# A change to a kernel

A Trainium2 kernel in raw Bass for eight cores. Each change is traced through the code before it is run; then its result is given, and at the end why.

## The inputs

From the reference program:

~~~python
D_MODEL = 1024
BATCH = 16
SEQ = 256
DEPTH = 1
DEC_BATCH = 4
DEC_SEQ = 1024
PAST_LEN = 256
GRID_W = 64
HEAD_DIM = 64
N_Q_HEADS = 8
N_KV_HEADS = 2
GQA_GROUP = N_Q_HEADS // N_KV_HEADS
Q_W = N_Q_HEADS * HEAD_DIM
KV_W = N_KV_HEADS * HEAD_DIM
LRU_W = 512
LRU_BLOCKS = 8
LRU_BW = LRU_W // LRU_BLOCKS
LRU_C = 8.0
CONV_W = 4
MIX_W = Q_W + LRU_W
IN_W = Q_W + 2 * KV_W + 2 * LRU_W
D_FF = 4 * D_MODEL
WINDOW = 128
BLK = 128
ROT_HALF = HEAD_DIM // 2
N_FREQ = ROT_HALF // 2
ROPE_THETA = 10000.0
NORM_EPS = 1e-6
NEG_INF = -1e30
def setup_inputs(seed: int = 0) -> dict:
    key = jax.random.key(seed)
    ks = jax.random.split(key, 32)
    n = jax.random.normal
    f32 = jnp.float32
    u = jax.random.uniform(ks[20], (DEPTH, 2, LRU_W), f32, minval=0.9, maxval=0.999)
    s = u ** (1.0 / LRU_C)
    lam = jnp.log(s) - jnp.log1p(-s)
    return {
        "x_prompt": n(ks[0], (BATCH, SEQ, D_MODEL), f32),
        "x_sample": n(ks[1], (DEC_BATCH, DEC_SEQ, D_MODEL), f32),
        "c": n(ks[2], (DEC_BATCH, D_MODEL), f32),
        "cache_k": n(ks[3], (DEC_BATCH, DEPTH, PAST_LEN, N_KV_HEADS, HEAD_DIM), f32),
        "cache_v": n(ks[4], (DEC_BATCH, DEPTH, PAST_LEN, N_KV_HEADS, HEAD_DIM), f32),
        "state_lru": n(ks[5], (DEC_BATCH, DEPTH, 2, LRU_W), f32),
        "c_ctx": n(ks[6], (D_MODEL,), f32),
        "mod_w": n(ks[7], (DEPTH, D_MODEL, 6 * D_MODEL), f32) * (0.5 * D_MODEL ** -0.5),
        "mod_b": n(ks[8], (DEPTH, 6 * D_MODEL), f32) * 0.02,
        "g_pre_mix": 1.0 + 0.05 * n(ks[9], (DEPTH, D_MODEL), f32),
        "g_post_mix": 1.0 + 0.05 * n(ks[10], (DEPTH, D_MODEL), f32),
        "g_pre_mlp": 1.0 + 0.05 * n(ks[11], (DEPTH, D_MODEL), f32),
        "g_post_mlp": 1.0 + 0.05 * n(ks[12], (DEPTH, D_MODEL), f32),
        "w_in": n(ks[13], (DEPTH, D_MODEL, IN_W), f32) * D_MODEL ** -0.5,
        "w_out": n(ks[14], (DEPTH, MIX_W, D_MODEL), f32) * MIX_W ** -0.5,
        "attn_sink": 0.5 * n(ks[15], (DEPTH, N_Q_HEADS), f32),
        "conv_w": n(ks[16], (DEPTH, CONV_W, LRU_W), f32) * CONV_W ** -0.5,
        "conv_b": 0.02 * n(ks[17], (DEPTH, LRU_W), f32),
        "lru_w_r": n(ks[18], (DEPTH, 2, LRU_BLOCKS, LRU_BW, LRU_BW), f32) * LRU_BW ** -0.5,
        "lru_b_r": 0.02 * n(ks[19], (DEPTH, 2, LRU_W), f32),
        "lru_w_i": n(ks[21], (DEPTH, 2, LRU_BLOCKS, LRU_BW, LRU_BW), f32) * LRU_BW ** -0.5,
        "lru_b_i": 0.02 * n(ks[22], (DEPTH, 2, LRU_W), f32),
        "lru_lam": lam,
        "mlp_w_up": n(ks[23], (DEPTH, D_MODEL, D_FF), f32) * D_MODEL ** -0.5,
        "mlp_w_down": n(ks[24], (DEPTH, D_FF, D_MODEL), f32) * D_FF ** -0.5,
    }
~~~

## The kernel

This version passes the check below. Parts that the changes do not touch are left out, as marked.

~~~python
import numpy as np
from contextlib import ExitStack
import concourse.bass as bass
import concourse.mybir as mybir
from concourse.bass_utils import run_bass_kernel_spmd
F32 = mybir.dt.float32
BF16 = mybir.dt.bfloat16
AF = mybir.ActivationFunctionType
ALU = mybir.AluOpType
D = 1024
NT = 1024
NTT = 8
DFF = 4096
V_CONVW = 0
V_CONVB = 16
V_BR = 20
V_BI = 28
V_LAM = 36
V_H0 = 44
V_FLAG = 52
V_CTXB = 53
V_C1 = 54
V_MB = 64
V_GP = 80
NVEC = 88
V_HC1 = 88
V_HBR = 96
V_HBI = 104
NVEC2 = 112
MOD = {4: ("gate", 0), 5: ("gate", 1), 6: ("shift", 0), 7: ("shift", 1), 8: ("scale", 0), 9: ("scale", 1), 10: ("gate", 0), 11: ("gate", 1)}
MOD_BUF = [0, 1, 2, 3, 4, 5, 6, 5, 6, 5, 6, 5]
MODW_USE = [1, 1, 1, 1, 1, 1, 1, 2, 2, 3, 3, 4]
MB_IDX = {4: 0, 5: 1, 8: 2, 9: 3, 10: 4, 11: 5}
UNITS = []
for _i in range(8):
# ... lines 36 to 40 left out
NU = len(UNITS)
FIRST = [min(k for k, u in enumerate(UNITS) if u[0] == m) for m in range(16)]
LAST = [max(k for k, u in enumerate(UNITS) if u[0] == m) for m in range(16)]
NPT = 10
PV_AT = {LAST[m] + 2 + c: (m, c) for m in range(16) for c in range(4)}
NORM_AT = {LAST[m] + 7: m for m in range(16)}
MIXT_AT = {LAST[2 * i + 1] + 9: i for i in range(8)}
MIXC_AT = {LAST[2 * i + 1] + 10: i for i in range(8)}
NSTEP = NU + 12
LRU_AT = {"gate0": 0, "gate1": 2, "gate2": 4, "gate3": 6, "a": 8, "a2": 9, "sqrt": 11, "ux": 12, "u": 14, "scan0": 16, "scan1": 18, "sum": 19,
          "lx0": 1, "lx1": 5, "edges": 7, "conv0": 8, "tap0": 10, "tap1": 13, "tap2": 17, "xcb": 18}
STEPS = [[] for _ in range(NSTEP)]
# ... lines 53 to 56 left out
                STEPS[20 * (_c - 1) + 4 + _off].append((_what, _c + 1))
        else:
            STEPS[20 * (_c - 1) + 4 + _off].append((_what, _c))
RP_AT = {1: 5, 3: 6, 5: 7, 7: 8, 9: 9}
MOD_AT = {6: 4, 10: 5, 22: 6, 28: 7, 36: 8, 42: 9, 50: 10, 56: 11}
PRE = [("lx", n) for n in range(4)] + [("lg", m) for m in range(4)]
for _m in range(4, 8):
    PRE += [("gate", 2 * _m - 8), ("gate", 2 * _m - 7), ("lg", _m)]
PRE += [("rp", j) for j in range(5)] + [("kv", t) for t in range(8)]
GEN = []
for _t in range(NSTEP):
    for _what, _c in STEPS[_t]:
        if _what[:4] == "gate":
            GEN += [("gate", 8 * _c + 2 * int(_what[4])), ("gate", 8 * _c + 2 * int(_what[4]) + 1)]
        if _what in ("lx0", "lx1"):
            GEN.append(("lx", 2 * _c + int(_what[2])))
    if _t in RP_AT:
        GEN.append(("rp", RP_AT[_t]))
    if _t in MOD_AT:
        GEN.append(("mod", MOD_AT[_t]))
BANK = {use: k % 8 for k, use in enumerate(PRE)}
BANK.update({use: 6 + k % 2 for k, use in enumerate(GEN)})
BEFORE = {b: a for a, b in zip(PRE, PRE[8:])}
BEFORE.update({b: a for a, b in zip(GEN, GEN[2:])})
UPS = [(4 * pc + cc, th) for pc in range(8) for th in range(2) for cc in range(4)]
def build():
    nc = bass.Bass("TRN2", target_bir_lowering=False)
    def din(name, shape, dt=F32):
        return nc.dram_tensor(name, list(shape), dt, kind="ExternalInput").ap()
    def dout(name, shape, dt=F32):
        return nc.dram_tensor(name, list(shape), dt, kind="ExternalOutput").ap()
# ... lines 88 to 95 left out
    wlg_d = din("w_lg_p", [128, 8 * 512])
# ... lines 97 to 107 left out
    gatew_d = din("gatew", [128, 16 * 128])
# ... lines 109 to 112 left out
    x1s_d = nc.dram_tensor("x1_scratch", [NT, D], F32).ap()
    cv_src = cv_d.rearrange("(b p) n -> p b n", p=128)
    with ExitStack() as stack:
        def sb(name, shape, dt):
            return stack.enter_context(nc.sbuf_tensor(name, list(shape), dt))
        def sem(name):
            return stack.enter_context(nc.semaphore(name))
        def sems(name, n):
            return [sem("%s%d" % (name, i)) for i in range(n)]
        XA = sb("XA", [128, 16384], F32)
        XB = sb("XB", [128, 16384], F32)
        RC = sb("RC", [128, 8, 1024], BF16)
        RD = sb("RD", [128, 8, 1024], BF16)
        RF = sb("RF", [128, 4, 1024], F32)
        STG = sb("STG", [128, 4, 1024], F32)
        HB = sb("HB", [128, 2, 1024], BF16)
        ident = sb("identb", [128, 128], BF16)
        identf = sb("identf", [128, 128], F32)
        gatew = sb("gatew_s", [128, 16, 128], BF16)
# ... lines 132 to 139 left out
        DEN = sb("den", [128, 2, 4], F32)
        RI = sb("ri", [128, 2, 4], F32)
        FS = sb("FS", [128, 32], F32)
        PS = [stack.enter_context(nc.psum_tensor("ps%d" % i, [128, 1024], F32)) for i in range(4)]
        def bank(b):
            return PS[b // 2][:, (b % 2) * 512:(b % 2) * 512 + 512]
        def carve(region, off_b, nbytes, dt, pattern=None, **kw):
            ap = region[:, off_b // 4:(off_b + nbytes) // 4]
            if dt != F32:
                ap = ap.bitcast(dt)
            if pattern:
                ap = ap.rearrange(pattern, **kw)
            return ap
        wlx = carve(XA, 0, 8192, BF16, "p (k n) -> p k n", k=8)
        wlg = carve(XA, 8192, 8192, BF16, "p (k n) -> p k n", k=8)
# ... lines 155 to 161 left out
        MBR = [MBR0[:, :], carve(XA, 63488, 2048, F32)]
        actT = XA[:, :].bitcast(BF16).rearrange("p (c n) -> p c n", c=32)
        LXB = [carve(XB, i * 4160, 4144, F32, "p (s n) -> p s n", s=4) for i in range(2)]
        XC = [carve(XB, 8320, 4096, F32), STG[:, 3, :]]
        XCB = [carve(XB, 12416, 2048, BF16), HB[:, 0, :]]
# ... lines 167 to 169 left out
        HS = [carve(XB, 26752 + i * 4096, 4096, F32) for i in range(2)]
        GLG = carve(XB, 34944, 8192, BF16, "p (c n) -> p c n", c=4)
        kT = carve(XB, 43136, 2560, BF16)
        V = carve(XB, 45696, 2600, BF16, "p (b g n) -> p b g n", b=10, g=2)
        KVS = [carve(XB, 48320 + 1024 * t, 1024, F32) for t in range(8)]
        RPC = [carve(XA, 8192 + 4096 * i, 2048, F32) for i in range(2)] + [carve(XA, 28672, 2048, F32)]
        RPS = [carve(XA, 10240 + 4096 * i, 2048, F32) for i in range(2)] + [carve(XA, 30720, 2048, F32)]
        PT = [carve(XB, 56512 + 1024 * i, 1024, BF16) for i in range(8)] + [carve(XA, 59904 + 1024 * i, 1024, BF16) for i in range(2)]
        wdn = XB[:, :].bitcast(BF16).rearrange("p (c n) -> p c n", c=32)
        RDH = [RD[:, 4 * i:4 * i + 4, :].rearrange("p a n -> p (a n)") for i in range(2)]
        A32 = carve(XA, 32768, 8192, BF16)
        A48 = carve(XA, 49152, 8192, BF16)
        STG23 = STG[:, 2:4, :].bitcast(BF16).rearrange("p a n -> p (a n)")
        MODW = [carve(XB, i * 8192, 8192, BF16) for i in range(4)] + [RDH[0], A32, A48]
        hT = RC
        h2T = RC
        mixT = RD
        XS = [STG[:, i, :] for i in range(4)] + [RF[:, i, :] for i in range(4)]
        WUP = [A48, A32, STG23, RDH[0], RDH[1], STG23, RDH[0], RDH[1]]
        gg1, gs2, shift2, gg2 = (RF[:, i, :] for i in range(4))
        MOD_DST = {4: gg1, 5: gg1, 6: shift2, 7: shift2, 8: gs2, 9: gs2, 10: gg2, 11: gg2}
        ckst = HB[:, 0, :].bitcast(F32)
        X1 = [carve(XA, 4096 * t, 4096, F32) for t in range(4)] + [carve(XB, 49152 + 4096 * t, 4096, F32) for t in range(4)]
        ET = [carve(XA, 40960 + 4096 * t, 4096, F32) for t in range(2)]
        EU = [STG[:, 0, :], STG[:, 1, :]]
        RL = [STG[:, i // 2, (i % 2) * 512:(i % 2) * 512 + 512] for i in range(4)]
        EJ = carve(XA, 57344, 2048, BF16)
        MIXS = [HB[:, 1, 512 * i:512 * i + 512] for i in range(2)]
        FST = HB[:, 1, :].bitcast(F32)[0:32, 0:128]
        fl = vecs[:, V_FLAG:V_FLAG + 1]
        def vcol(n):
            return vecs[:, n:n + 1]
        d_vecs, d_cvs, d_ident, d_identf, d_sinks, d_rope = (sem(n) for n in ("d_vecs", "d_cvs", "d_ident", "d_identf", "d_sinks", "d_rope"))
        d_masks, d_gatew, d_wkv, d_wq, d_wlx, d_wlg, d_wout, d_cv, d_ck = (sem(n) for n in ("d_masks", "d_gatew", "d_wkv", "d_wq", "d_wlx", "d_wlg", "d_wout", "d_cv", "d_ck"))
        d_modw, d_gb, d_mbr = sems("d_modw", 7), sem("d_gb"), sems("d_mbr", 2)
        d_xa, d_kvo, d_xe, d_x1s = sems("d_xa", 2), sem("d_kvo"), sems("d_xe", 2), sems("d_x1s", 8)
        d_wup, d_wdn, d_xg, d_y = sems("d_wup", 8), sem("d_wdn"), sems("d_xg", 2), sems("d_y", 2)
        d_nst = sem("d_nst")
        silu_ok, silub_ok, gemc_ok, modc_ok, gemv_ok, modadd, mod_ok = (sem(n) for n in ("silu_ok", "silub_ok", "gemc_ok", "modc_ok", "gemv_ok", "modadd", "mod_ok"))
        lam_ok, vec_ok, sinke_ok, vones_ok, ckt_ok, kctx_ok = (sem(n) for n in ("lam_ok", "vec_ok", "sinke_ok", "vones_ok", "ckt_ok", "kctx_ok"))
        a_sq, a_ln, a_rstd, a_xs, a_tr, a_hTa, a_hTd = (sem(n) for n in ("a_sq", "a_ln", "a_rstd", "a_xs", "a_tr", "a_hTa", "a_hTd"))
        kv_mm, kv_cp, v_cp, rp_mm, rp_rd, rp_s, rp_out, lg_mm, glg_ok = (sem(n) for n in ("kv_mm", "kv_cp", "v_cp", "rp_mm", "rp_rd", "rp_s", "rp_out", "lg_mm", "glg_ok"))
        s_ok, p_ok, pv_ok, den_ok, rec_ok, mixa_ok, mixt_ok, mixc_ok = (sem(n) for n in ("s_ok", "p_ok", "pv_ok", "den_ok", "rec_ok", "mixa_ok", "mixt_ok", "mixc_ok"))
        lx_mm, lx_cp, lx_edge, conv0, conv, xcb_ok, gate_mm, tanh_ok, aexp, a2_ok, sqrt_ok, usx_ok, u_ok, hs_ok, fs_ok, hsum, mixl_ok, lx_edge2 = (
            sem(n) for n in ("lx_mm", "lx_cp", "lx_edge", "conv0", "conv", "xcb_ok", "gate_mm", "tanh_ok", "aexp", "a2_ok", "sqrt_ok", "usx_ok", "u_ok", "hs_ok", "fs_ok", "hsum", "mixl_ok", "lx_edge2"))
# ... lines 215 to 218 left out
        def pe_gemc(pe, n):
            pe.wait_ge(d_modw[n], 16)
            wt = MODW[n].rearrange("p (k n) -> p k n", k=8)
            for j in range(4):
                for k in range(8):
                    ins = pe.matmul(bank(7)[:, 4 * n + j:4 * n + j + 1], lhsT=wt[:, k, j * 128:(j + 1) * 128], rhs=siluT[:, k:k + 1], start=k == 0, stop=k == 7)
            ins.then_inc(gemc_ok, 1)
        def pe_gemv(pe, n, b):
            pe.wait_ge(d_modw[MOD_BUF[n]], 16 * MODW_USE[n])
            wt = MODW[MOD_BUF[n]].rearrange("p (k n) -> p k n", k=8)
            for k in range(8):
                ins = pe.matmul(bank(b), lhsT=siluB[:, k, :], rhs=wt[:, k, :], start=k == 0, stop=k == 7)
            ins.then_inc(gemv_ok, 1)
        def pe_before(pe, use):
            before = BEFORE.get(use)
            if before is None:
                return
            kind, n = before
            if kind == "lx":
                pe.wait_ge(lx_cp, n + 1)
            elif kind == "gate":
                pe.wait_ge(tanh_ok, n + 1)
            elif kind == "mod":
                pe.wait_ge(modadd, n - 3)
            elif kind == "rp":
                pe.wait_ge(rp_rd, 2 * n + 2)
            elif kind == "lg":
                pe.wait_ge(glg_ok, n + 1)
            elif kind == "kv":
                pe.wait_ge(kv_cp, n + 1)
        def pe_xT(pe, q):
            g, k = q // 8, q % 8
            if k == 0:
                pe.wait_ge(a_xs, 4 * g + 4)
            if q >= 7:
                done = q - 7
                pe.wait_ge(a_hTd if done % 2 else a_hTa, done // 2 + 1)
            for t in range(4):
                ins = pe.transpose(out=bank(q % 7)[:, t * 128:(t + 1) * 128], in_=XS[4 * g + t][:, k * 128:(k + 1) * 128], identity=identf[:])
            ins.then_inc(a_tr, 1)
        def pe_proj(pe, out, wt, col, th, done):
            for k in range(8):
                ins = pe.matmul(out, lhsT=wt[:, k, col:col + 128], rhs=hT[:, k, th * 512:(th + 1) * 512], start=k == 0, stop=k == 7)
            ins.then_inc(done, 1)
        def pe_rp(pe, j):
            th, jj = j // 5, j % 5
            b = BANK[("rp", j)]
            pe_before(pe, ("rp", j))
            if jj == 0:
                pe_proj(pe, bank(b), wkv, 0, th, rp_mm)
            else:
                pe_proj(pe, bank(b), wq, (jj - 1) * 128, th, rp_mm)
        def pe_lx(pe, c, th):
            pe_before(pe, ("lx", 2 * c + th))
            pe_proj(pe, bank(BANK[("lx", 2 * c + th)]), wlx, c * 128, th, lx_mm)
        def pe_lg(pe, m):
            pe_before(pe, ("lg", m))
            pe_proj(pe, bank(BANK[("lg", m)]), wlg, (m // 2) * 128, m % 2, lg_mm)
        def pe_gates(pe, c, r):
            gi, th = r // 2, r % 2
            if r == 0:
                pe.wait_ge(xcb_ok, c + 1)
            for dd in range(2):
                use = ("gate", 8 * c + 2 * r + dd)
                pe_before(pe, use)
                pe.matmul(bank(BANK[use]), lhsT=gatew[:, (gi * 2 + dd) * 4 + c, :], rhs=XCB[c % 2][:, th * 512:(th + 1) * 512], start=True, stop=True).then_inc(gate_mm, 1)
        def pe_S(pe, k):
            m, col, slot, ctx = UNITS[k]
            i, g = m // 2, m % 2
            if k >= 3:
                pe.wait_ge(p_ok, k - 2)
            out = bank(k % 3).rearrange("p (c n) -> p c n", c=4)
            ins = pe.matmul(out, lhsT=kT[g * 64:(g + 1) * 64, col:col + 128], rhs=qT[g * 64:(g + 1) * 64, :, i * 128:(i + 1) * 128], start=True, stop=slot is None)
            if slot is not None:
                mk = masks[:, (i % 2) * 2 + slot, :].unsqueeze(1).broadcast_to([128, 4, 128])
                ins = pe.matmul(out, lhsT=ident[:], rhs=mk, start=False, stop=True)
            ins.then_inc(s_ok, 1)
        def pe_PV(pe, m, c):
            g = m % 2
            if c == 0:
                pe.wait_ge(p_ok, LAST[m] + 1)
                if m >= 2:
                    pe.wait_ge(mixa_ok, m - 1)
            for k in range(FIRST[m], LAST[m] + 1):
                vb = UNITS[k][1] // 128
                ins = pe.matmul(bank(3 + g)[:, c * 65:c * 65 + 65], lhsT=PT[k % NPT][:, c * 128:(c + 1) * 128], rhs=V[:, vb, g, :], start=k == FIRST[m], stop=k == LAST[m])
            ins.then_inc(pv_ok, 1)
        def pe_mixT(pe, i):
            pe.wait_ge(mixa_ok, 2 * i + 2)
            if i >= 1:
                pe.wait_ge(mixc_ok, i)
            bb = bank(5).bitcast(BF16)
            for c in range(4):
                ins = pe.transpose(out=bb[:, c * 128:(c + 1) * 128], in_=MIXS[i % 2][:, c * 128:(c + 1) * 128], identity=ident[:])
            ins.then_inc(mixt_ok, 1)
        def tensor_program(pe):
# ... lines 315 to 328 left out
            pe.wait_ge(d_wlx, 16)
            for n in range(4):
                pe_lx(pe, n // 2, n % 2)
            pe.wait_ge(d_wlg, 16)
            for m in range(8):
                if m == 4:
                    pe.wait_ge(d_gatew, 16)
                if m >= 4:
                    pe_gates(pe, 0, m - 4)
                pe_lg(pe, m)
            pe.wait_ge(d_wkv, 16)
            pe.wait_ge(d_wq, 16)
            for j in range(5):
# ... lines 342 to 344 left out
                for k in range(8):
                    ins = pe.matmul(bank(BANK[("kv", t)])[:, 0:256], lhsT=hT[:, k, t * 128:(t + 1) * 128], rhs=wkv[:, k, 0:256], start=k == 0, stop=k == 7)
                ins.then_inc(kv_mm, 1)
            pe.wait_ge(d_ident, 16)
            pe.wait_ge(d_masks, 16)
            pe.wait_ge(glg_ok, 8)
            pe.wait_ge(rp_out, 5)
            pe.wait_ge(silub_ok, 8)
            pe.wait_ge(v_cp, 8)
            pe.wait_ge(kv_cp, 8)
            pe.wait_ge(d_cv, 32)
            pe.wait_ge(vones_ok, 1)
            pe_S(pe, 0)
            pe_S(pe, 1)
            for t in range(NSTEP):
                if t + 2 == FIRST[6]:
                    pe.wait_ge(rp_out, 6)
                if t + 2 == FIRST[8]:
                    pe.wait_ge(rp_out, 10)
                if t + 2 < NU:
                    pe_S(pe, t + 2)
                for what, c in STEPS[t]:
                    if what[:4] == "gate":
                        pe_gates(pe, c, int(what[4]))
                    if what in ("lx0", "lx1"):
                        pe_lx(pe, c, int(what[2]))
                if t in RP_AT:
                    pe_rp(pe, RP_AT[t])
                if t in MOD_AT:
                    pe_before(pe, ("mod", MOD_AT[t]))
                    pe_gemv(pe, MOD_AT[t], BANK[("mod", MOD_AT[t])])
# ... lines 376 to 430 left out
        def act_exp(act, k):
            m, col, slot, ctx = UNITS[k]
            act.wait_ge(s_ok, k + 1)
            if k >= NPT:
                act.wait_ge(pv_ok, 4 * (UNITS[k - NPT][0] + 1))
            act.activation(out=PT[k % NPT], in_=bank(k % 3), func=AF.Exp, scale=0.125, bias=vcol(V_CTXB) if ctx else 0.0).then_inc(p_ok, 1)
        def act_mixc(act, i):
            act.wait_ge(mixt_ok, i + 1)
            act.activation(out=mixT[:, 0:4, i * 128:(i + 1) * 128], in_=bank(5).bitcast(BF16)[:, 0:512].rearrange("p (c n) -> p c n", c=4), func=AF.Copy).then_inc(mixc_ok, 1)
        def act_lxcp(act, c, th):
            act.wait_ge(lx_mm, 2 * c + th + 1)
            if c >= 2:
                act.wait_ge(conv, 3 * (c - 1))
            act.activation(out=LXB[c % 2][:, 2 * th:2 * th + 2, 2:258], in_=bank(BANK[("lx", 2 * c + th)]).rearrange("p (s n) -> p s n", s=2), func=AF.Copy).then_inc(lx_cp, 1)
        def act_lru(act, c, r):
            if r < 4:
                gi, th = r // 2, r % 2
                if c >= 1 and th == 0:
                    act.wait_ge(u_ok, 2 * c)
                    if gi == 1:
                        act.wait_ge(hs_ok, 2 * c)
                for dd in range(2):
                    n = 8 * c + 2 * r + dd
                    act.wait_ge(gate_mm, n + 1)
                    dst = (T1 if gi == 0 else T3)[dd]
                    act.activation(out=dst[:, th * 512:(th + 1) * 512], in_=bank(BANK[("gate", n)]), func=AF.Tanh, scale=0.5,
                                   bias=vcol((V_HBR if gi == 0 else V_HBI) + dd * 4 + c)).then_inc(tanh_ok, 1)
            if r == 4:
                act.wait_ge(tanh_ok, 8 * c + 4)
                for dd in range(2):
                    act.activation(out=T2[dd], in_=T1[dd], func=AF.Exp, scale=vcol(V_HC1 + dd * 4 + c), bias=vcol(V_HC1 + dd * 4 + c)).then_inc(aexp, 1)
            if r == 5:
                for dd in range(2):
                    act.wait_ge(a2_ok, 2 * c + dd + 1)
                    act.activation(out=T1[dd], in_=T1[dd], func=AF.Sqrt, scale=-0.25, bias=0.25).then_inc(sqrt_ok, 1)
        def scalar_program(act):
# ... lines 467 to 488 left out
            for q in range(0, 16, 2):
                g, k = q // 8, q % 8
                act.wait_ge(a_tr, q + 1)
                act.activation(out=hT[:, k, g * 512:(g + 1) * 512], in_=bank(q % 7), func=AF.Identity, scale=modc[:, 8 + k:9 + k], bias=modc[:, k:k + 1]).then_inc(a_hTa, 1)
            act.wait_ge(gemc_ok, 4)
            act.wait_ge(vec_ok, 2)
            for n in range(4):
                act_lxcp(act, n // 2, n % 2)
            for m in range(8):
                if m >= 4:
                    act_lru(act, 0, m - 4)
                act.wait_ge(lg_mm, m + 1)
                act.activation(out=GLG[:, m // 2, (m % 2) * 512:(m % 2) * 512 + 512], in_=bank(BANK[("lg", m)]), func=AF.Gelu).then_inc(glg_ok, 1)
            act_lru(act, 0, 4)
            act_lru(act, 0, 5)
            act.wait_ge(vones_ok, 1)
            for t in range(NTT):
                act.wait_ge(kv_mm, t + 1)
                act.activation(out=V[:, t, :, 0:64], in_=bank(BANK[("kv", t)])[:, 128:256].rearrange("p (g n) -> p g n", g=2), func=AF.Copy).then_inc(v_cp, 1)
                act.activation(out=KVS[t], in_=bank(BANK[("kv", t)])[:, 0:256], func=AF.Copy).then_inc(kv_cp, 1)
            act.wait_ge(d_sinks, 16)
            act.activation(out=sinks[:], in_=sinks[:], func=AF.Exp).then_inc(sinke_ok, 1)
            for t in range(NSTEP):
                if t < NU:
                    act_exp(act, t)
                if t in MIXC_AT:
                    act.wait_ge(gemv_ok, 1)
                    act_mixc(act, MIXC_AT[t])
                for what, c in STEPS[t]:
# ... lines 518 to 587 left out
        def dve_norm(dve, m):
            i, g = m // 2, m % 2
            o = bank(3 + g)[:, 0:260].rearrange("p (j n) -> p j n", j=4)
            dve.wait_ge(pv_ok, 4 * m + 4)
            dve.tensor_tensor(out=DEN[:, g, :].unsqueeze(2), in0=o[:, :, 64:65], in1=sinks[:, 4 * g:4 * g + 4].unsqueeze(2), op=ALU.add).then_inc(den_ok, 1)
            dve.wait_ge(den_ok, m + 1)
            dve.reciprocal(out=RI[:, g, :], in_=DEN[:, g, :]).then_inc(rec_ok, 1)
            dve.wait_ge(rec_ok, m + 1)
            if i >= 2:
                dve.wait_ge(mixt_ok, i - 1)
            dve.tensor_tensor(out=MIXS[i % 2].rearrange("p (j n) -> p j n", j=4)[:, :, g * 64:(g + 1) * 64], in0=o[:, :, 0:64],
                              in1=RI[:, g, :].unsqueeze(2).broadcast_to([128, 4, 64]), op=ALU.mult).then_inc(mixa_ok, 1)
        def dve_rope(dve, j):
            th = j // 5
            b = BANK[("rp", j)]
            dve.wait_ge(rp_mm, j + 1)
            if j >= 3:
                dve.wait_ge(rp_out, j - 2)
            m = j % 3
            dve.stream_shuffle(out=RPS[m], in_=bank(b), mask=[(lane + 16) % 32 for lane in range(32)]).then_inc(rp_rd, 1)
            dve.tensor_tensor(out=RPC[m], in0=bank(b), in1=ropeC[:, th * 512:(th + 1) * 512], op=ALU.mult).then_inc(rp_rd, 1)
        def dve_edges(dve, c):
            lxb = LXB[c % 2]
            dve.wait_ge(lx_cp, 2 * c + 2)
            dve.memset(lxb[:, 0:1, 0:2], 0.0)
            dve.memset(lxb[:, 3:4, 258:259], 0.0)
            dve.tensor_scalar(out=lxb[:, 1:4, 0:2], in0=lxb[:, 0:3, 256:258], scalar1=fl, scalar2=None, op0=ALU.mult)
            dve.tensor_scalar(out=lxb[:, 0:3, 258:259], in0=lxb[:, 1:4, 2:3], scalar1=fl, scalar2=None, op0=ALU.mult).then_inc(lx_edge, 1)
        def dve_conv(dve, c, n):
            j = (0, 1, 3)[n]
            xc3 = XC[c % 2].rearrange("p (s n) -> p s n", s=4)
            if n == 0:
                dve.wait_ge(conv0, c + 1)
                dve.wait_ge(lx_edge, c + 1)
            else:
                dve.wait_ge(conv, 3 * c + n)
            dve.scalar_tensor_tensor(out=xc3, in0=LXB[c % 2][:, :, j:j + 256], scalar=vcol(V_CONVW + j * 4 + c), in1=xc3, op0=ALU.mult, op1=ALU.add).then_inc(conv, 1)
        def dve_lru(dve, c, r):
            if r == 4:
                for dd in range(2):
                    dve.wait_ge(aexp, 2 * c + dd + 1)
                    dve.tensor_tensor(out=T1[dd], in0=T2[dd], in1=T2[dd], op=ALU.mult).then_inc(a2_ok, 1)
            if r == 5:
                for dd in range(2):
                    dve.wait_ge(sqrt_ok, 2 * c + dd + 1)
                    dve.tensor_tensor(out=T1[dd], in0=T1[dd], in1=XC[c % 2], op=ALU.mult).then_inc(usx_ok, 1)
            if r == 6:
                for dd in range(2):
                    dve.wait_ge(usx_ok, 2 * c + dd + 1)
                    dve.scalar_tensor_tensor(out=T3[dd], in0=T3[dd], scalar=1.0, in1=T1[dd], op0=ALU.add, op1=ALU.mult).then_inc(u_ok, 1)
                a3 = [T2[dd].rearrange("p (s n) -> p s n", s=4) for dd in range(2)]
                dve.tensor_scalar(out=a3[0][:, 1:4, 0:1], in0=a3[0][:, 1:4, 0:1], scalar1=fl, scalar2=None, op0=ALU.mult).then_inc(lx_edge2, 1)
                dve.tensor_scalar(out=a3[1][:, 0:3, 255:256], in0=a3[1][:, 0:3, 255:256], scalar1=fl, scalar2=None, op0=ALU.mult).then_inc(lx_edge2, 1)
            if r in (7, 8):
                dd = r - 7
                vb = dd * 4 + c
                h0 = vcol(V_H0 + vb)
                hs = HS[dd]
                fs3 = FS[:, :].rearrange("p (s q) -> p s q", s=4)[:, :, vb:vb + 1]
                dve.wait_ge(u_ok, 2 * c + dd + 1)
                dve.wait_ge(lx_edge2, 2 * c + dd + 1)
                if c >= 1:
                    dve.wait_ge(mixl_ok, c)
                if dd == 0:
                    dve.tensor_tensor_scan(out=hs, data0=T2[0], data1=T3[0], initial=h0, op0=ALU.mult, op1=ALU.add).then_inc(hs_ok, 1)
                else:
                    dve.tensor_tensor_scan(out=hs[:, ::-1], data0=T2[1][:, ::-1], data1=T3[1][:, ::-1], initial=h0, op0=ALU.mult, op1=ALU.add).then_inc(hs_ok, 1)
                dve.wait_ge(hs_ok, 2 * c + dd + 1)
                at = 255 if dd == 0 else 0
                dve.tensor_copy(out=fs3, in_=hs.rearrange("p (s n) -> p s n", s=4)[:, :, at:at + 1]).then_inc(fs_ok, 1)
        def vector_program(dve):
# ... lines 659 to 674 left out
                dve.tensor_scalar(out=hT[:, k, g * 512:(g + 1) * 512], in0=bank(q % 7), scalar1=modc[:, 8 + k:9 + k], scalar2=modc[:, k:k + 1], op0=ALU.mult, op1=ALU.add).then_inc(a_hTd, 1)
            dve.wait_ge(d_rope, 32)
            dve_edges(dve, 0)
            for n in range(3):
                dve_conv(dve, 0, n)
            dve_edges(dve, 1)
            for n in range(3):
                dve_conv(dve, 1, n)
            dve.wait_ge(lg_mm, 8)
            dve_rope(dve, 0)
            dve_lru(dve, 0, 4)
            dve_rope(dve, 1)
            dve_rope(dve, 2)
            dve_lru(dve, 0, 5)
            dve_rope(dve, 3)
            dve_rope(dve, 4)
            dve_lru(dve, 0, 6)
            dve_lru(dve, 0, 7)
            dve_lru(dve, 0, 8)
            dve.wait_ge(sinke_ok, 1)
            for t in range(NSTEP):
                if t in RP_AT:
                    dve_rope(dve, RP_AT[t])
                if t in NORM_AT:
                    dve_norm(dve, NORM_AT[t])
                if t in MOD_AT:
                    if MOD_AT[t] == 4:
                        dve.wait_ge(d_gb, 64)
                    dve_mod(dve, MOD_AT[t], BANK[("mod", MOD_AT[t])])
                for what, c in STEPS[t]:
# ... lines 705 to 749 left out
        def pool_modw(pool, n):
            pool.dma_start(out=MODW[MOD_BUF[n]], in_=modw_d[n]).then_inc(d_modw[MOD_BUF[n]], 16)
        def pool_wup(pool, pc):
            pool.dma_start(out=WUP[pc], in_=wup_d[pc]).then_inc(d_wup[pc], 16)
        def pool_wdn(pool, q):
            pool.dma_start(out=wdn[:, q * 4:(q + 1) * 4, :].rearrange("p c n -> p (c n)"), in_=wdn_d[:, q * 4096:(q + 1) * 4096]).then_inc(d_wdn, 16)
        def pool_rope(pool, j):
            th, jj = j // 5, j % 5
            pool.wait_ge(rp_rd, 2 * j + 2)
            m = j % 3
            pool.tensor_tensor(out=RPS[m], in0=RPS[m], in1=ropeS[:, th * 512:(th + 1) * 512], op=ALU.mult).then_inc(rp_s, 1)
            pool.wait_ge(rp_s, j + 1)
            dst = kT[:, th * 512:(th + 1) * 512] if jj == 0 else qT[:, jj - 1, th * 512:(th + 1) * 512]
            pool.tensor_tensor(out=dst, in0=RPC[m], in1=RPS[m], op=ALU.add).then_inc(rp_out, 1)
        def pool_xcb(pool, c):
            pool.wait_ge(conv, 3 * c + 3)
            if c >= 2:
                pool.wait_ge(gate_mm, 8 * (c - 1))
            pool.tensor_copy(out=XCB[c % 2], in_=XC[c % 2]).then_inc(xcb_ok, 1)
        def pool_conv0(pool, c):
            pool.wait_ge(lx_cp, 2 * c + 2)
            if c >= 2:
                pool.wait_ge(usx_ok, 2 * (c - 1))
                pool.wait_ge(xcb_ok, c - 1)
            pool.tensor_scalar(out=XC[c % 2].rearrange("p (s n) -> p s n", s=4), in0=LXB[c % 2][:, :, 2:258], scalar1=vcol(V_CONVW + 8 + c), scalar2=vcol(V_CONVB + c),
                               op0=ALU.mult, op1=ALU.add).then_inc(conv0, 1)
        def pool_sum(pool, c):
            pool.wait_ge(fs_ok, 2 * c + 2)
            pool.tensor_tensor(out=HS[0], in0=HS[0], in1=HS[1], op=ALU.add).then_inc(hsum, 1)
            pool.wait_ge(hsum, c + 1)
            pool.tensor_tensor(out=mixT[:, 4 + c, :], in0=HS[0], in1=GLG[:, c, :], op=ALU.mult).then_inc(mixl_ok, 1)
        def gpsimd_program(pool):
            pool.wait_ge(d_xa[1], 16)
            for n in range(4):
                pool_modw(pool, n)
            pool.dma_start(out=wlx.rearrange("p k n -> p (k n)"), in_=wlx_d).then_inc(d_wlx, 16)
            pool.dma_start(out=wlg.rearrange("p k n -> p (k n)"), in_=wlg_d).then_inc(d_wlg, 16)
            pool.dma_start(out=gatew[:], in_=gatew_d.rearrange("p (m n) -> p m n", m=16)).then_inc(d_gatew, 16)
            pool.dma_start(out=wkv.rearrange("p k n -> p (k n)"), in_=wkv_d).then_inc(d_wkv, 16)
            pool.dma_start(out=wq.rearrange("p k n -> p (k n)"), in_=wq_d).then_inc(d_wq, 16)
            pool.dma_start(out=masks, in_=mask_d.rearrange("p (m n) -> p m n", m=4)).then_inc(d_masks, 16)
            pool.dma_start(out=ident[:], in_=ident_d).then_inc(d_ident, 16)
            pool.wait_ge(vones_ok, 1)
            for g in range(2):
# ... lines 794 to 797 left out
            pool.wait_ge(d_rope, 32)
            pool_conv0(pool, 0)
            pool_conv0(pool, 1)
            pool_xcb(pool, 0)
            pool_xcb(pool, 1)
            for j in range(5):
                pool_rope(pool, j)
            pool_sum(pool, 0)
            for t in range(NSTEP):
                if t in RP_AT:
                    pool_rope(pool, RP_AT[t])
                for what, c in STEPS[t]:
                    if what == "conv0":
                        pool_conv0(pool, c)
                    if what == "xcb":
                        pool_xcb(pool, c)
                    if what == "sum":
                        pool_sum(pool, c)
                if t == 11:
                    pool.wait_ge(rp_out, 10)
                    pool_modw(pool, 6)
                    pool.wait_ge(gemv_ok, 2)
                    pool_modw(pool, 7)
                if t == 13:
                    pool.wait_ge(kv_mm, 8)
                    pool.wait_ge(rp_mm, 10)
                    pool.dma_start(out=wout.rearrange("p k n -> p (k n)"), in_=wout_d).then_inc(d_wout, 16)
                if t - 1 in MOD_AT and 6 <= MOD_AT[t - 1] < 10:
                    pool.wait_ge(gemv_ok, MOD_AT[t - 1] - 3)
                    pool_modw(pool, MOD_AT[t - 1] + 2)
                if t == 51:
                    pool.wait_ge(gemv_ok, 7)
                    pool_wup(pool, 0)
                if t == 57:
                    pool.wait_ge(gemv_ok, 8)
                    pool_wup(pool, 1)
            pool.wait_ge(mixl_ok, 4)
# ... lines 835 to 854 left out
        def sp_mbr(sp, n):
            u = MB_IDX[n]
            if u >= 2:
                sp.wait_ge(mod_ok, u - 1)
            sp.dma_start(out=MBR[u % 2], in_=modb_d[0:1, n * 512:(n + 1) * 512].broadcast_to([128, 512])).then_inc(d_mbr[u % 2], 16)
        def sync_program(sp):
# ... lines 861 to 885 left out
            sp.wait_ge(rp_out, 10)
            sp.dma_start(out=XA[:, 0:4096], in_=x_d[:, 0:4096]).then_inc(d_xe[0], 16)
            for n in (10, 11):
                sp_mbr(sp, n)
            sp.wait_ge(mixa_ok, 16)
            sp.wait_ge(mixl_ok, 4)
            sp.dma_start(out=XB[:, 12288:16384], in_=x_d[:, 4096:8192]).then_inc(d_xe[1], 16)
            sp.wait_ge(fst_cp, 1)
            sp.dma_start(out=nst_d, in_=FST).then_inc(d_nst, 16)
            for t in range(NTT):
# ... lines 896 to 914 left out
            def _(e):
                tensor_program(e)
            @block.scalar
            def _(e):
                scalar_program(e)
            @block.vector
            def _(e):
                vector_program(e)
            @block.gpsimd
            def _(e):
                gpsimd_program(e)
            @block.sync
            def _(e):
                sync_program(e)
    return nc
N_Q_HEADS = 8
HEAD_DIM = 64
# ... lines 932 to 941 left out
    def parts(w, cols):
        return np.ascontiguousarray(w[:, cols].reshape(-1, 128, len(cols)).transpose(1, 0, 2).reshape(128, -1))
# ... lines 944 to 955 left out
    def pl(v):
        return np.asarray(v, f32).reshape(4, 128).T
# ... lines 958 to 969 left out
    gatew = np.zeros((128, 16, 128), f32)
# ... lines 971 to 976 left out
    gatew = gatew.reshape(128, 16 * 128)
# ... lines 978 to 1017 left out
    for core in range(8):
# ... lines 1019 to 1043 left out
_CACHE = {}
# ... lines 1045 to 1058 left out
~~~

## The check

Each version is built for the chip and then run in the instruction-level simulator with its race detector on. The run must end, and the outputs must be finite and agree with the reference within bounds. A version can fail by a data race, a semaphore race, a deadlock, NaN or inf, wrong values, a read of memory that it has not written, or a refusal by the build. The simulator fills memory that was never written with NaN and refuses most reads of bytes that still belong to an earlier tile.

## Change 1, to the kernel above

~~~diff
--- before.py
+++ after.py
@@ -28,8 +28,8 @@
 V_HBI = 104
 NVEC2 = 112
 MOD = {4: ("gate", 0), 5: ("gate", 1), 6: ("shift", 0), 7: ("shift", 1), 8: ("scale", 0), 9: ("scale", 1), 10: ("gate", 0), 11: ("gate", 1)}
-MOD_BUF = [0, 1, 2, 3, 4, 5, 6, 5, 6, 5, 6, 5]
-MODW_USE = [1, 1, 1, 1, 1, 1, 1, 2, 2, 3, 3, 4]
+MOD_BUF = [0, 1, 2, 3, 4, 5, 6, 7, 5, 6, 7, 5]
+MODW_USE = [1, 1, 1, 1, 1, 1, 1, 1, 2, 2, 2, 3]
 MB_IDX = {4: 0, 5: 1, 8: 2, 9: 3, 10: 4, 11: 5}
 UNITS = []
 for _i in range(8):
@@ -57,12 +57,12 @@
                 STEPS[20 * (_c - 1) + 4 + _off].append((_what, _c + 1))
         else:
             STEPS[20 * (_c - 1) + 4 + _off].append((_what, _c))
-RP_AT = {1: 5, 3: 6, 5: 7, 7: 8, 9: 9}
-MOD_AT = {6: 4, 10: 5, 22: 6, 28: 7, 36: 8, 42: 9, 50: 10, 56: 11}
-PRE = [("lx", n) for n in range(4)] + [("lg", m) for m in range(4)]
-for _m in range(4, 8):
-    PRE += [("gate", 2 * _m - 8), ("gate", 2 * _m - 7), ("lg", _m)]
-PRE += [("rp", j) for j in range(5)] + [("kv", t) for t in range(8)]
+MOD_AT = {2: 4, 4: 5, 20: 6, 26: 7, 34: 8, 40: 9, 48: 10, 54: 11}
+PRE = [("lx", n) for n in range(4)] + [("rp", j) for j in range(5)] + [("kv", t) for t in range(8)] + [("gate", n) for n in range(8)]
+for _m in range(8):
+    PRE.append(("lg", _m))
+    if _m < 5:
+        PRE.append(("rp", 5 + _m))
 GEN = []
 for _t in range(NSTEP):
     for _what, _c in STEPS[_t]:
@@ -70,10 +70,9 @@
             GEN += [("gate", 8 * _c + 2 * int(_what[4])), ("gate", 8 * _c + 2 * int(_what[4]) + 1)]
         if _what in ("lx0", "lx1"):
             GEN.append(("lx", 2 * _c + int(_what[2])))
-    if _t in RP_AT:
-        GEN.append(("rp", RP_AT[_t]))
     if _t in MOD_AT:
         GEN.append(("mod", MOD_AT[_t]))
+S_BANK = [0, 1, 2, 5]
 BANK = {use: k % 8 for k, use in enumerate(PRE)}
 BANK.update({use: 6 + k % 2 for k, use in enumerate(GEN)})
 BEFORE = {b: a for a, b in zip(PRE, PRE[8:])}
@@ -172,15 +171,15 @@
         kT = carve(XB, 43136, 2560, BF16)
         V = carve(XB, 45696, 2600, BF16, "p (b g n) -> p b g n", b=10, g=2)
         KVS = [carve(XB, 48320 + 1024 * t, 1024, F32) for t in range(8)]
-        RPC = [carve(XA, 8192 + 4096 * i, 2048, F32) for i in range(2)] + [carve(XA, 28672, 2048, F32)]
-        RPS = [carve(XA, 10240 + 4096 * i, 2048, F32) for i in range(2)] + [carve(XA, 30720, 2048, F32)]
+        RPC = [carve(XB, 56512 + 4096 * i, 2048, F32) for i in range(2)] + [carve(XA, 28672, 2048, F32)]
+        RPS = [carve(XB, 58560 + 4096 * i, 2048, F32) for i in range(2)] + [carve(XA, 30720, 2048, F32)]
         PT = [carve(XB, 56512 + 1024 * i, 1024, BF16) for i in range(8)] + [carve(XA, 59904 + 1024 * i, 1024, BF16) for i in range(2)]
         wdn = XB[:, :].bitcast(BF16).rearrange("p (c n) -> p c n", c=32)
         RDH = [RD[:, 4 * i:4 * i + 4, :].rearrange("p a n -> p (a n)") for i in range(2)]
         A32 = carve(XA, 32768, 8192, BF16)
         A48 = carve(XA, 49152, 8192, BF16)
         STG23 = STG[:, 2:4, :].bitcast(BF16).rearrange("p a n -> p (a n)")
-        MODW = [carve(XB, i * 8192, 8192, BF16) for i in range(4)] + [RDH[0], A32, A48]
+        MODW = [carve(XB, i * 8192, 8192, BF16) for i in range(4)] + [RDH[0], A32, A48, carve(XB, 48320, 8192, BF16)]
         hT = RC
         h2T = RC
         mixT = RD
@@ -201,7 +200,7 @@
             return vecs[:, n:n + 1]
         d_vecs, d_cvs, d_ident, d_identf, d_sinks, d_rope = (sem(n) for n in ("d_vecs", "d_cvs", "d_ident", "d_identf", "d_sinks", "d_rope"))
         d_masks, d_gatew, d_wkv, d_wq, d_wlx, d_wlg, d_wout, d_cv, d_ck = (sem(n) for n in ("d_masks", "d_gatew", "d_wkv", "d_wq", "d_wlx", "d_wlg", "d_wout", "d_cv", "d_ck"))
-        d_modw, d_gb, d_mbr = sems("d_modw", 7), sem("d_gb"), sems("d_mbr", 2)
+        d_modw, d_gb, d_mbr = sems("d_modw", 8), sem("d_gb"), sems("d_mbr", 2)
         d_xa, d_kvo, d_xe, d_x1s = sems("d_xa", 2), sem("d_kvo"), sems("d_xe", 2), sems("d_x1s", 8)
         d_wup, d_wdn, d_xg, d_y = sems("d_wup", 8), sem("d_wdn"), sems("d_xg", 2), sems("d_y", 2)
         d_nst = sem("d_nst")
@@ -285,29 +284,29 @@
         def pe_S(pe, k):
             m, col, slot, ctx = UNITS[k]
             i, g = m // 2, m % 2
-            if k >= 3:
-                pe.wait_ge(p_ok, k - 2)
-            out = bank(k % 3).rearrange("p (c n) -> p c n", c=4)
+            if k >= 4:
+                pe.wait_ge(p_ok, k - 3)
+            out = bank(S_BANK[k % 4]).rearrange("p (c n) -> p c n", c=4)
             ins = pe.matmul(out, lhsT=kT[g * 64:(g + 1) * 64, col:col + 128], rhs=qT[g * 64:(g + 1) * 64, :, i * 128:(i + 1) * 128], start=True, stop=slot is None)
             if slot is not None:
                 mk = masks[:, (i % 2) * 2 + slot, :].unsqueeze(1).broadcast_to([128, 4, 128])
                 ins = pe.matmul(out, lhsT=ident[:], rhs=mk, start=False, stop=True)
             ins.then_inc(s_ok, 1)
         def pe_PV(pe, m, c):
-            g = m % 2
+            i, g = m // 2, m % 2
             if c == 0:
                 pe.wait_ge(p_ok, LAST[m] + 1)
                 if m >= 2:
                     pe.wait_ge(mixa_ok, m - 1)
+                if m >= 3 and g == 1:
+                    pe.wait_ge(mixc_ok, i)
             for k in range(FIRST[m], LAST[m] + 1):
                 vb = UNITS[k][1] // 128
                 ins = pe.matmul(bank(3 + g)[:, c * 65:c * 65 + 65], lhsT=PT[k % NPT][:, c * 128:(c + 1) * 128], rhs=V[:, vb, g, :], start=k == FIRST[m], stop=k == LAST[m])
             ins.then_inc(pv_ok, 1)
         def pe_mixT(pe, i):
             pe.wait_ge(mixa_ok, 2 * i + 2)
-            if i >= 1:
-                pe.wait_ge(mixc_ok, i)
-            bb = bank(5).bitcast(BF16)
+            bb = bank(4).bitcast(BF16)
             for c in range(4):
                 ins = pe.transpose(out=bb[:, c * 128:(c + 1) * 128], in_=MIXS[i % 2][:, c * 128:(c + 1) * 128], identity=ident[:])
             ins.then_inc(mixt_ok, 1)
@@ -329,13 +328,6 @@
             pe.wait_ge(d_wlx, 16)
             for n in range(4):
                 pe_lx(pe, n // 2, n % 2)
-            pe.wait_ge(d_wlg, 16)
-            for m in range(8):
-                if m == 4:
-                    pe.wait_ge(d_gatew, 16)
-                if m >= 4:
-                    pe_gates(pe, 0, m - 4)
-                pe_lg(pe, m)
             pe.wait_ge(d_wkv, 16)
             pe.wait_ge(d_wq, 16)
             for j in range(5):
@@ -345,31 +337,33 @@
                 for k in range(8):
                     ins = pe.matmul(bank(BANK[("kv", t)])[:, 0:256], lhsT=hT[:, k, t * 128:(t + 1) * 128], rhs=wkv[:, k, 0:256], start=k == 0, stop=k == 7)
                 ins.then_inc(kv_mm, 1)
+            pe.wait_ge(d_gatew, 16)
+            for r in range(4):
+                pe_gates(pe, 0, r)
+            pe.wait_ge(d_wlg, 16)
+            for m in range(8):
+                pe_lg(pe, m)
+                if m < 5:
+                    pe_rp(pe, 5 + m)
             pe.wait_ge(d_ident, 16)
             pe.wait_ge(d_masks, 16)
             pe.wait_ge(glg_ok, 8)
-            pe.wait_ge(rp_out, 5)
+            pe.wait_ge(rp_out, 10)
             pe.wait_ge(silub_ok, 8)
             pe.wait_ge(v_cp, 8)
             pe.wait_ge(kv_cp, 8)
             pe.wait_ge(d_cv, 32)
             pe.wait_ge(vones_ok, 1)
-            pe_S(pe, 0)
-            pe_S(pe, 1)
+            for k in range(3):
+                pe_S(pe, k)
             for t in range(NSTEP):
-                if t + 2 == FIRST[6]:
-                    pe.wait_ge(rp_out, 6)
-                if t + 2 == FIRST[8]:
-                    pe.wait_ge(rp_out, 10)
-                if t + 2 < NU:
-                    pe_S(pe, t + 2)
+                if t + 3 < NU:
+                    pe_S(pe, t + 3)
                 for what, c in STEPS[t]:
                     if what[:4] == "gate":
                         pe_gates(pe, c, int(what[4]))
                     if what in ("lx0", "lx1"):
                         pe_lx(pe, c, int(what[2]))
-                if t in RP_AT:
-                    pe_rp(pe, RP_AT[t])
                 if t in MOD_AT:
                     pe_before(pe, ("mod", MOD_AT[t]))
                     pe_gemv(pe, MOD_AT[t], BANK[("mod", MOD_AT[t])])
@@ -433,15 +427,18 @@
             act.wait_ge(s_ok, k + 1)
             if k >= NPT:
                 act.wait_ge(pv_ok, 4 * (UNITS[k - NPT][0] + 1))
-            act.activation(out=PT[k % NPT], in_=bank(k % 3), func=AF.Exp, scale=0.125, bias=vcol(V_CTXB) if ctx else 0.0).then_inc(p_ok, 1)
+            act.activation(out=PT[k % NPT], in_=bank(S_BANK[k % 4]), func=AF.Exp, scale=0.125, bias=vcol(V_CTXB) if ctx else 0.0).then_inc(p_ok, 1)
         def act_mixc(act, i):
             act.wait_ge(mixt_ok, i + 1)
-            act.activation(out=mixT[:, 0:4, i * 128:(i + 1) * 128], in_=bank(5).bitcast(BF16)[:, 0:512].rearrange("p (c n) -> p c n", c=4), func=AF.Copy).then_inc(mixc_ok, 1)
+            act.activation(out=mixT[:, 0:4, i * 128:(i + 1) * 128], in_=bank(4).bitcast(BF16)[:, 0:512].rearrange("p (c n) -> p c n", c=4), func=AF.Copy).then_inc(mixc_ok, 1)
         def act_lxcp(act, c, th):
             act.wait_ge(lx_mm, 2 * c + th + 1)
             if c >= 2:
                 act.wait_ge(conv, 3 * (c - 1))
             act.activation(out=LXB[c % 2][:, 2 * th:2 * th + 2, 2:258], in_=bank(BANK[("lx", 2 * c + th)]).rearrange("p (s n) -> p s n", s=2), func=AF.Copy).then_inc(lx_cp, 1)
+        def act_xcb(act, c):
+            act.wait_ge(conv, 3 * c + 3)
+            act.activation(out=XCB[c % 2], in_=XC[c % 2], func=AF.Copy).then_inc(xcb_ok, 1)
         def act_lru(act, c, r):
             if r < 4:
                 gi, th = r // 2, r % 2
@@ -494,20 +491,23 @@
             act.wait_ge(vec_ok, 2)
             for n in range(4):
                 act_lxcp(act, n // 2, n % 2)
-            for m in range(8):
-                if m >= 4:
-                    act_lru(act, 0, m - 4)
-                act.wait_ge(lg_mm, m + 1)
-                act.activation(out=GLG[:, m // 2, (m % 2) * 512:(m % 2) * 512 + 512], in_=bank(BANK[("lg", m)]), func=AF.Gelu).then_inc(glg_ok, 1)
-            act_lru(act, 0, 4)
-            act_lru(act, 0, 5)
+            act_xcb(act, 0)
             act.wait_ge(vones_ok, 1)
             for t in range(NTT):
                 act.wait_ge(kv_mm, t + 1)
                 act.activation(out=V[:, t, :, 0:64], in_=bank(BANK[("kv", t)])[:, 128:256].rearrange("p (g n) -> p g n", g=2), func=AF.Copy).then_inc(v_cp, 1)
                 act.activation(out=KVS[t], in_=bank(BANK[("kv", t)])[:, 0:256], func=AF.Copy).then_inc(kv_cp, 1)
+            for r in range(4):
+                act_lru(act, 0, r)
+            act_xcb(act, 1)
+            act_lru(act, 0, 4)
+            act_lru(act, 0, 5)
+            for m in range(8):
+                act.wait_ge(lg_mm, m + 1)
+                act.activation(out=GLG[:, m // 2, (m % 2) * 512:(m % 2) * 512 + 512], in_=bank(BANK[("lg", m)]), func=AF.Gelu).then_inc(glg_ok, 1)
             act.wait_ge(d_sinks, 16)
             act.activation(out=sinks[:], in_=sinks[:], func=AF.Exp).then_inc(sinke_ok, 1)
+            act.wait_ge(rp_out, 10)
             for t in range(NSTEP):
                 if t < NU:
                     act_exp(act, t)
@@ -675,26 +675,26 @@
                 dve.tensor_scalar(out=hT[:, k, g * 512:(g + 1) * 512], in0=bank(q % 7), scalar1=modc[:, 8 + k:9 + k], scalar2=modc[:, k:k + 1], op0=ALU.mult, op1=ALU.add).then_inc(a_hTd, 1)
             dve.wait_ge(d_rope, 32)
             dve_edges(dve, 0)
+            dve_rope(dve, 0)
             for n in range(3):
                 dve_conv(dve, 0, n)
+            for j in range(1, 5):
+                dve_rope(dve, j)
             dve_edges(dve, 1)
             for n in range(3):
                 dve_conv(dve, 1, n)
-            dve.wait_ge(lg_mm, 8)
-            dve_rope(dve, 0)
+            dve_rope(dve, 5)
+            dve_rope(dve, 6)
             dve_lru(dve, 0, 4)
-            dve_rope(dve, 1)
-            dve_rope(dve, 2)
+            dve_rope(dve, 7)
+            dve_rope(dve, 8)
             dve_lru(dve, 0, 5)
-            dve_rope(dve, 3)
-            dve_rope(dve, 4)
+            dve_rope(dve, 9)
             dve_lru(dve, 0, 6)
             dve_lru(dve, 0, 7)
             dve_lru(dve, 0, 8)
             dve.wait_ge(sinke_ok, 1)
             for t in range(NSTEP):
-                if t in RP_AT:
-                    dve_rope(dve, RP_AT[t])
                 if t in NORM_AT:
                     dve_norm(dve, NORM_AT[t])
                 if t in MOD_AT:
@@ -763,8 +763,8 @@
             pool.tensor_tensor(out=dst, in0=RPC[m], in1=RPS[m], op=ALU.add).then_inc(rp_out, 1)
         def pool_xcb(pool, c):
             pool.wait_ge(conv, 3 * c + 3)
-            if c >= 2:
-                pool.wait_ge(gate_mm, 8 * (c - 1))
+            pool.wait_ge(gate_mm, 8 * (c - 1))
+            pool.wait_ge(xcb_ok, c)
             pool.tensor_copy(out=XCB[c % 2], in_=XC[c % 2]).then_inc(xcb_ok, 1)
         def pool_conv0(pool, c):
             pool.wait_ge(lx_cp, 2 * c + 2)
@@ -777,16 +777,17 @@
             pool.wait_ge(fs_ok, 2 * c + 2)
             pool.tensor_tensor(out=HS[0], in0=HS[0], in1=HS[1], op=ALU.add).then_inc(hsum, 1)
             pool.wait_ge(hsum, c + 1)
+            pool.wait_ge(glg_ok, 8)
             pool.tensor_tensor(out=mixT[:, 4 + c, :], in0=HS[0], in1=GLG[:, c, :], op=ALU.mult).then_inc(mixl_ok, 1)
         def gpsimd_program(pool):
             pool.wait_ge(d_xa[1], 16)
             for n in range(4):
                 pool_modw(pool, n)
             pool.dma_start(out=wlx.rearrange("p k n -> p (k n)"), in_=wlx_d).then_inc(d_wlx, 16)
-            pool.dma_start(out=wlg.rearrange("p k n -> p (k n)"), in_=wlg_d).then_inc(d_wlg, 16)
-            pool.dma_start(out=gatew[:], in_=gatew_d.rearrange("p (m n) -> p m n", m=16)).then_inc(d_gatew, 16)
             pool.dma_start(out=wkv.rearrange("p k n -> p (k n)"), in_=wkv_d).then_inc(d_wkv, 16)
             pool.dma_start(out=wq.rearrange("p k n -> p (k n)"), in_=wq_d).then_inc(d_wq, 16)
+            pool.dma_start(out=gatew[:], in_=gatew_d.rearrange("p (m n) -> p m n", m=16)).then_inc(d_gatew, 16)
+            pool.dma_start(out=wlg.rearrange("p k n -> p (k n)"), in_=wlg_d).then_inc(d_wlg, 16)
             pool.dma_start(out=masks, in_=mask_d.rearrange("p (m n) -> p m n", m=4)).then_inc(d_masks, 16)
             pool.dma_start(out=ident[:], in_=ident_d).then_inc(d_ident, 16)
             pool.wait_ge(vones_ok, 1)
@@ -798,14 +799,10 @@
             pool.wait_ge(d_rope, 32)
             pool_conv0(pool, 0)
             pool_conv0(pool, 1)
-            pool_xcb(pool, 0)
-            pool_xcb(pool, 1)
-            for j in range(5):
+            for j in range(10):
                 pool_rope(pool, j)
             pool_sum(pool, 0)
             for t in range(NSTEP):
-                if t in RP_AT:
-                    pool_rope(pool, RP_AT[t])
                 for what, c in STEPS[t]:
                     if what == "conv0":
                         pool_conv0(pool, c)
@@ -813,22 +810,30 @@
                         pool_xcb(pool, c)
                     if what == "sum":
                         pool_sum(pool, c)
-                if t == 11:
+                if t == 0:
                     pool.wait_ge(rp_out, 10)
                     pool_modw(pool, 6)
+                    pool.wait_ge(d_kvo, 64)
+                    pool_modw(pool, 7)
+                if t == 5:
                     pool.wait_ge(gemv_ok, 2)
-                    pool_modw(pool, 7)
-                if t == 13:
+                    pool_modw(pool, 8)
                     pool.wait_ge(kv_mm, 8)
                     pool.wait_ge(rp_mm, 10)
                     pool.dma_start(out=wout.rearrange("p k n -> p (k n)"), in_=wout_d).then_inc(d_wout, 16)
-                if t - 1 in MOD_AT and 6 <= MOD_AT[t - 1] < 10:
-                    pool.wait_ge(gemv_ok, MOD_AT[t - 1] - 3)
-                    pool_modw(pool, MOD_AT[t - 1] + 2)
-                if t == 51:
-                    pool.wait_ge(gemv_ok, 7)
+                if t == 21:
+                    pool.wait_ge(gemv_ok, 3)
+                    pool_modw(pool, 9)
+                if t == 27:
+                    pool.wait_ge(gemv_ok, 4)
+                    pool_modw(pool, 10)
+                if t == 35:
+                    pool.wait_ge(gemv_ok, 5)
+                    pool_modw(pool, 11)
+                if t == 41:
+                    pool.wait_ge(gemv_ok, 6)
                     pool_wup(pool, 0)
-                if t == 57:
+                if t == 55:
                     pool.wait_ge(gemv_ok, 8)
                     pool_wup(pool, 1)
             pool.wait_ge(mixl_ok, 4)
@@ -889,6 +894,7 @@
                 sp_mbr(sp, n)
             sp.wait_ge(mixa_ok, 16)
             sp.wait_ge(mixl_ok, 4)
+            sp.wait_ge(gemv_ok, 8)
             sp.dma_start(out=XB[:, 12288:16384], in_=x_d[:, 4096:8192]).then_inc(d_xe[1], 16)
             sp.wait_ge(fst_cp, 1)
             sp.dma_start(out=nst_d, in_=FST).then_inc(d_nst, 16)
~~~

### Trace

1. Hunks in order.
- `MOD_BUF`/`MODW_USE`: eight weight buffers instead of seven.
- `RP_AT` goes; `MOD_AT` moves earlier; `PRE` becomes lx, rp0-4, kv, gates, then lg interleaved with rp5-9; `GEN` loses rp; new `S_BANK`.
- `RPC`/`RPS` 0 and 1 move from XA 8192 to XB 56512; `MODW[7]` is XB 48320..56512; `d_modw` has 8 entries.
- `pe_S` uses banks 0,1,2,5; `pe_mixT`/`act_mixc` use bank 4; `pe_PV` gains a `mixc_ok` wait.
- PE, ACT, DVE and Pool prologues are reordered; `act_xcb` is new; `pool_xcb` now serves only c>=2.
- `pool_sum` waits `glg_ok` 8; Pool loads are rescheduled; SP waits `gemv_ok` 8.

2. Banks in PRE: lx0-3 are 0-3; rp0-4 are indices 4-8 (banks 4,5,6,7,0); kv0-7 are 9-16; gates 17-24; lg0 25, rp5 26, lg1 27, rp6 28, lg2 29, rp7 30, lg3 31, rp8 32, lg4 33, rp9 34, lg5-7 35-37. Guards: rp4 needs `lx_cp` 1; kv3 needs `rp_rd` 2; kv7 `rp_rd` 10; gate0 `kv_cp` 1; lg0 `tanh_ok` 1; rp8 `tanh_ok` 8; lg4 `glg_ok` 1; rp9 `rp_rd` 12; lg6 `rp_rd` 14; lg7 `glg_ok` 3. Each matches the bank's last reader. The kv loop's opening line is left out.

3. Does the new prologue deadlock? ACT: lxcp 0-3, xcb0, kv copies, tanh, xcb1, Exp, Sqrt, Gelu. DVE: edges0, rope0, conv0, rope1-4, edges1, conv1, rope5, rope6, lru4, rope7, rope8, lru5, rope9. `act_xcb(0)` needs `conv` 3; DVE needs `rp_mm` 1 and Pool's `conv0` 1, neither of which needs ACT past lxcp. PE gates need `xcb_ok` 1. `act_xcb(1)` needs `conv` 6, after rope4, which needs `rp_out` 2 from Pool; Pool is past both `pool_conv0`. DVE's lru4 follows rope6, whose rp6 needs `tanh_ok` 4, already given before Exp. Sqrt gets `a2_ok` then. rope8 needs rp8, `tanh_ok` 8. rope9 needs rp9, behind lg4, which needs the first Gelu; that follows Sqrt, whose `a2_ok` precedes rope7. No cycle.

4. Does early rope overwrite live bytes? RPC/RPS 0-1 cover XB 56512..64704, exactly PT[0..7]. The first exponentials wait `act.wait_ge(rp_out, 10)`, so the last Pool read has finished. The removed DVE wait `lg_mm` 8 protected wlg at XA 8192..16384, which ropes no longer write. RPC[2]/RPS[2], at XA 28672, keep their place, beyond wlx and wlg; the names left out there cannot be checked. Ring of three: `rp_out, j - 2` holds.

5. SP loads `XA[:, 0:4096]`, bytes 0..16384, after `rp_out` 10. That no longer implies lg5-7 are done, since rp9 precedes them. Does it overwrite wlg? The same load covers wlx, read by lx7 around step 29, which `rp_out` 10 (rp9 at step 9) never covered in the passing version. Some left-out wait must therefore order it after lx7. Lx7 follows lg7 on PE, and the Trainium skill's tensor engine page states matmuls start and complete in program order. The wait itself is in left-out SP lines.

6. `act_xcb(1)` writes HB row 0, also `ckst`. The cache-key transposes are not in the printed PE prologue, so they lie in the left-out lines before lx; their completion precedes lx_mm, lx_cp, conv, xcb. XC[0]'s rewrite by `pool_conv0(2)` waits `xcb_ok` 1 and `usx_ok` 2; closed.

7. Can different increments satisfy `xcb_ok`? ACT gives 1 and 2. Pool's c=2 first waits `xcb_ok` 2 and `gate_mm` 8, c=3 waits 3 and 16. Counts are ordered.

8. GEN: mod4 bank 6, gate8 bank 7, gate9 bank 6, mod5 bank 7, then lx4 bank 6. The first two have no BEFORE; PE's `glg_ok` 8, `rp_out` 10 and `kv_cp` 8 clear the banks. gate9 waits `modadd` 1, from DVE step 2, which nothing at step 4 feeds; mod5 waits `tanh_ok` 9, given by ACT at step 4. PE and GEN take STEPS before mod alike.

9. Scores: S(k) waits `p_ok` k-3 over four banks, right. S(3) is issued at step 0 into bank 5, last used by lg7, cleared by `glg_ok` 8. The exponential reads `S_BANK[k % 4]`, the same list.

10. Bank 4 now holds odd PV and mixT. mixT(i) waits `mixa_ok` 2i+2, so the odd norm has read. PV m=3 waits `mixc_ok` 1. If PV came before that mixT on PE, it would hang. UNITS lines are left out; a ±1 block window plus two context blocks gives 4 units at edges and 5 inside: LAST[1]=7, LAST[3]=17, LAST[13]=67, LAST[15]=75. mixT(0) at 16 precedes PV(3) at 19; mixT(1) at 26 precedes 29; mixT(6) at 76 precedes PV(15) at 77. ACT's mixc(6) at 77 needs `mixt_ok` 7. Any larger spacing also holds. mixT(i+1) follows PV(2i+3), which waited for mixc, so its removed wait is implied.

11. Weight buffers: buf 5 holds 5, 8, 11; buf 6 holds 6, 9; buf 7 holds 7, 10. USE counts 1,2,3 / 1,2 / 1,2 fit. Pool waits before reload: 8 after `gemv_ok` 2, 9 after 3, 10 after 4, 11 after 5, wup0 (A48) after 6, wup1 (A32) after 8. Each is the old use's count, and each follows the PE step by at least one. mod6 at step 20 needs load 6, issued at Pool step 0.

12. MODW[7] equals the KVS bytes. Pool waits `d_kvo` 64. Are there four output DMAs or more? With eight, 64 could be met early, with a read still in flight. Those SP lines are left out, so 64 cannot be confirmed; nothing printed contradicts it. SP's x load over XB 49152 on is held by `gemv_ok` 8, covering n=10, and Pool has also waited 8 before wdn.

13. wout over wkv/wq moves to step 5: `kv_mm` 8, `rp_mm` 10, and Pool's own `rp_out` 10 at step 0 for the RPC[2] area. RDH[0] as mixT rows 0-3: `gemv_ok` 1 is kept before `act_mixc`. GLG in `pool_sum(0)` has `glg_ok` 8, needed since lg moved; ACT reaches it without Pool's sum.

14. No printed line leads to a failure. The riskiest new access is mixT in bank 4, closed by `pe.wait_ge(mixc_ok, i)` with mixT issued earlier on PE. The remaining doubt is the `d_kvo` total and left-out SP waits. A pass is forecast; a race on KVS would be the next likeliest.

Verdict before the run: it passes the check (chance of passing: 77 in 100).

### Result

The version passed the check. It also gave the right result on a Trainium2 chip.

## Why change 1 passed

A near version failed with a data race:

~~~text
RaceCondition: Single-core race (core 0)
READ(XB) without proper synchronization with prior op WRITE(XB) which is Activation instruction #81, but this READ is only synchronized with Activation instructions through #80.
Prior Instruction I-2754 : ACT Activation out=[dt.bfloat16@XB_set+17984:[[32768, 128], [1, 512]]] in=[dt.float32@ps1_set+512:[[1024, 128], [1, 512]], 0, 1, 0] func=ActivationFunctionType.Gelu  update:S[glg_ok]++1
Current Instruction I-4179 :  PL TensorTensor out=[dt.bfloat16@RD_set+4096:[[8192, 128], [1, 1024]]] in=[dt.float32@XB_set+6688:[[16384, 128], [1, 1024]], dt.bfloat16@XB_set+17472:[[32768, 128], [1, 1024]]] op=AluOpType.mult  update:S[mixl_ok]++1
~~~

From that version to this one:

~~~diff
--- before.py
+++ after.py
@@ -778,4 +778,5 @@
             pool.tensor_tensor(out=HS[0], in0=HS[0], in1=HS[1], op=ALU.add).then_inc(hsum, 1)
             pool.wait_ge(hsum, c + 1)
+            pool.wait_ge(glg_ok, 8)
             pool.tensor_tensor(out=mixT[:, 4 + c, :], in0=HS[0], in1=GLG[:, c, :], op=ALU.mult).then_inc(mixl_ok, 1)
         def gpsimd_program(pool):
~~~

The easiest break was `pool_sum(pool, 0)` reading `GLG[:, 0, :]` before both Gelus had written it. In the kernel before the change, ACT ran all eight Gelus before `act_lru(act, 0, 4)` and `act_lru(act, 0, 5)`. `fs_ok` 2 rests on `sqrt_ok`, signalled later on ACT, whose queue a skill page calls strict FIFO; that order covered `GLG`.

The change puts the Gelus after Sqrt, so `fs_ok` no longer covers them all. `pool.wait_ge(glg_ok, 8)` does, and ACT reaches that count without any `pool_sum`.

The near version lacks only this line. Its message names the Gelu writing bf16 `XB_set+17984`, 512 elements, and the Pool multiply reading `XB_set+17472`, 1024 elements. In bytes these are 35968 and 34944, so the Gelu wrote the second half of chunk 0, m = 1. "through #80" is likely Gelu m = 0: lg4 waits `glg_ok` 1, rp9 follows lg4, and rope9 precedes the scans behind `fs_ok`. Nothing there waits for Gelu 1.

The deciding rule comes from code and message: with no drain or barrier between, a reader on another engine of what a compute instruction wrote needs a wait reaching, directly or through a chain of waits, the writer's own increment or that of a later compute instruction on its engine.

The trace in hindsight. Step 13 decided it: "`pool_sum(0)` has `glg_ok` 8, needed since lg moved" is the line whose absence the near run punishes, and the step also shows ACT gets there. No step is found false. Step 14 names bank 4 as the riskiest access; the near run broke at `GLG`, which step 13 had closed. Steps 5, 6, 10, 12 and part of 13 rest on left-out lines: the SP waits, the `ckst` readers, `UNITS`, the number of `d_kvo` increments and the place of `wout`. The pass shows no reported race or hang from these in this run; it does not reveal the unseen lines.

To carry over. When a change moves a producer later on its engine, find each reader on another engine that was covered only by a later signal of that engine, and check that it now waits for the producer's own count or that this signal still comes after the producer.
